# Placement of the low-order weight split in SBUF and the rule that frees a weight slot for the next load

A Trainium2 kernel in raw Bass, reviewed for correctness before it was run.

## The reference

~~~python
import jax, jax.numpy as jnp
from jax import lax
import numpy as np
D_MODEL = 1024
BATCH = 1
SEQ = 256
DEPTH = 2
N_META = 16
N_HEADS = 16
N_KV_HEADS = 4
HEAD_DIM = 64
GQA_GROUP = N_HEADS // N_KV_HEADS
WINDOW = 128
BLOCK = 128
FRONT_PAD = (-N_META) % BLOCK
POOL_WINDOWS = (2, 4, 8, 16)
N_POOL_GROUPS = len(POOL_WINDOWS)
POOL_GROUP_DIM = D_MODEL // 8
POOL_DIM = N_POOL_GROUPS * POOL_GROUP_DIM
Q_DIM = N_HEADS * HEAD_DIM
KV_DIM = N_KV_HEADS * HEAD_DIM
IN_COLS = POOL_DIM + Q_DIM + 2 * KV_DIM + 2 * D_MODEL
SPLITS = [POOL_DIM, POOL_DIM + Q_DIM, POOL_DIM + Q_DIM + KV_DIM,
          POOL_DIM + Q_DIM + 2 * KV_DIM, POOL_DIM + Q_DIM + 2 * KV_DIM + D_MODEL]
D_FF = ((8 * D_MODEL // 3 + 127) // 128) * 128
RMS_EPS = 1e-6
NEG_INF = -1e30
FFN1_PRE, FFN1_POST, MIX_PRE, MIX_POST, FFN2_PRE, FFN2_POST = range(6)
kernel_name = "hybrid_pool_swa_gated_macaron"
def rmsnorm(x, g):
    xf = x.astype(jnp.float32)
    y = xf * lax.rsqrt(jnp.mean(xf * xf, axis=-1, keepdims=True) + RMS_EPS)
    return (y * g.astype(jnp.float32)).astype(x.dtype)
def swiglu(x, w_in, w_out):
    gate, up = jnp.split(x @ w_in, 2, axis=-1)
    return (jax.nn.silu(gate) * up) @ w_out
def alibi_slopes():
    m = 2.0 ** (-8.0 * np.arange(1, N_HEADS + 1) / N_HEADS)
    return jnp.asarray(m, dtype=jnp.float32).reshape(N_KV_HEADS, GQA_GROUP)
def pool_mixer(u, w_grp, scale, w_proj):
    B, L, _ = u.shape
    ug = u.reshape(B, L, N_POOL_GROUPS, POOL_GROUP_DIM)
    cs = jnp.cumsum(ug.astype(jnp.float32), axis=1)
    cs = jnp.pad(cs, ((0, 0), (1, 0), (0, 0), (0, 0)))
    t1 = jnp.arange(1, L + 1, dtype=jnp.int32)[:, None]
    win = jnp.asarray(POOL_WINDOWS, dtype=jnp.int32)[None, :]
    lag = jnp.maximum(t1 - win, 0)
    lagged = cs[:, lag, jnp.arange(N_POOL_GROUPS)[None, :], :]
    count = jnp.minimum(t1, win).astype(jnp.float32)
    pooled = (cs[:, 1:] - lagged) / count[None, :, :, None]
    mixed = (pooled - ug.astype(jnp.float32)).astype(u.dtype)
    mixed = jnp.einsum('blgc,gcd->blgd', mixed, w_grp).reshape(B, L, POOL_DIM) * scale
    return mixed @ w_proj
def swa_attention(q, k, v, sinks):
    B, L = q.shape[0], q.shape[1]
    Lp = L + FRONT_PAD
    nb = Lp // BLOCK
    padf = lambda a: jnp.pad(a, ((0, 0), (FRONT_PAD, 0), (0, 0), (0, 0)))
    qb = padf(q).reshape(B, nb, BLOCK, N_KV_HEADS, GQA_GROUP, HEAD_DIM)
    kb = padf(k).reshape(B, nb, BLOCK, N_KV_HEADS, HEAD_DIM)
    vb = padf(v).reshape(B, nb, BLOCK, N_KV_HEADS, HEAD_DIM)
    shift = lambda a: jnp.concatenate([jnp.zeros_like(a[:, :1]), a[:, :-1]], axis=1)
    kk = jnp.concatenate([shift(kb), kb], axis=2)
    vv = jnp.concatenate([shift(vb), vb], axis=2)
    k_meta, v_meta = k[:, :N_META], v[:, :N_META]
    scale = HEAD_DIM ** -0.5
    s_band = jnp.einsum('bnqkgd,bnskd->bnkgqs', qb, kk,
                        preferred_element_type=jnp.float32) * scale
    s_meta = jnp.einsum('bnqkgd,bmkd->bnkgqm', qb, k_meta,
                        preferred_element_type=jnp.float32) * scale
    q_pos = jnp.arange(Lp, dtype=jnp.int32).reshape(nb, BLOCK)
    k_pos = (jnp.arange(nb, dtype=jnp.int32)[:, None] - 1) * BLOCK + jnp.arange(2 * BLOCK, dtype=jnp.int32)[None, :]
    dist = q_pos[:, :, None] - k_pos[:, None, :]
    band_ok = (dist >= 0) & (dist < WINDOW) & (k_pos[:, None, :] >= FRONT_PAD)
    alibi_d = jnp.where(k_pos[:, None, :] >= FRONT_PAD + N_META, dist, 0).astype(jnp.float32)
    slopes = alibi_slopes()
    bias_band = jnp.where(band_ok[:, None, None],
                          -slopes[None, :, :, None, None] * alibi_d[:, None, None],
                          NEG_INF)
    s_band = s_band + bias_band[None]
    meta_pos = FRONT_PAD + jnp.arange(N_META, dtype=jnp.int32)
    meta_ok = (q_pos[:, :, None] - meta_pos[None, None, :]) >= WINDOW
    s_meta = jnp.where(meta_ok[None, :, None, None], s_meta, NEG_INF)
    sink = sinks.astype(jnp.float32).reshape(N_KV_HEADS, GQA_GROUP)[None, None, :, :, None, None]
    sink = jnp.broadcast_to(sink, s_band.shape[:-1] + (1,))
    logits = jnp.concatenate([s_band, s_meta, sink], axis=-1)
    probs = jax.nn.softmax(logits, axis=-1).astype(v.dtype)
    p_band = probs[..., :2 * BLOCK]
    p_meta = probs[..., 2 * BLOCK:2 * BLOCK + N_META]
    out = (jnp.einsum('bnkgqs,bnskd->bnqkgd', p_band, vv)
           + jnp.einsum('bnkgqm,bmkd->bnqkgd', p_meta, v_meta))
    return out.reshape(B, Lp, Q_DIM)[:, FRONT_PAD:]
def setup_inputs(seed: int = 0) -> dict:
    key = jax.random.key(seed)
    ks = jax.random.split(key, 13)
    nrm = lambda k, shape, fan_in: jax.random.normal(k, shape, jnp.float32) * (fan_in ** -0.5)
    x = jax.random.normal(ks[0], (BATCH, SEQ, D_MODEL), jnp.float32)
    meta_tokens = jax.random.normal(ks[1], (N_META, D_MODEL), jnp.float32)
    norm_g = 1.0 + 0.05 * jax.random.normal(ks[2], (DEPTH, 6, D_MODEL), jnp.float32)
    ffn_w_in = nrm(ks[3], (DEPTH, 2, D_MODEL, 2 * D_FF), D_MODEL)
    ffn_w_out = nrm(ks[4], (DEPTH, 2, D_FF, D_MODEL), D_FF)
    w_in = nrm(ks[5], (DEPTH, D_MODEL, IN_COLS), D_MODEL)
    pool_w_grp = nrm(ks[6], (DEPTH, N_POOL_GROUPS, POOL_GROUP_DIM, POOL_GROUP_DIM), POOL_GROUP_DIM)
    pool_scale = 1.0 + 0.05 * jax.random.normal(ks[7], (DEPTH, POOL_DIM), jnp.float32)
    w_pool_proj = nrm(ks[8], (DEPTH, POOL_DIM, D_MODEL), POOL_DIM)
    sinks = 0.5 * jax.random.normal(ks[9], (DEPTH, N_HEADS), jnp.float32)
    w_attn_proj = nrm(ks[10], (DEPTH, Q_DIM, D_MODEL), Q_DIM)
    w_o = nrm(ks[11], (DEPTH, D_MODEL, D_MODEL), D_MODEL)
    return {"x": x, "meta_tokens": meta_tokens, "norm_g": norm_g,
            "ffn_w_in": ffn_w_in, "ffn_w_out": ffn_w_out, "w_in": w_in,
            "pool_w_grp": pool_w_grp, "pool_scale": pool_scale,
            "w_pool_proj": w_pool_proj, "sinks": sinks,
            "w_attn_proj": w_attn_proj, "w_o": w_o}
def reference(x, meta_tokens, norm_g, ffn_w_in, ffn_w_out, w_in, pool_w_grp,
              pool_scale, w_pool_proj, sinks, w_attn_proj, w_o):
    B = x.shape[0]
    meta = jnp.broadcast_to(meta_tokens.astype(x.dtype)[None], (B, N_META, D_MODEL))
    h = jnp.concatenate([meta, x], axis=1)
    L = h.shape[1]
    for l in range(DEPTH):
        g = norm_g[l]
        h = h + 0.5 * rmsnorm(swiglu(rmsnorm(h, g[FFN1_PRE]), ffn_w_in[l, 0], ffn_w_out[l, 0]), g[FFN1_POST])
        hn = rmsnorm(h, g[MIX_PRE])
        u_pool, q, k, v, gate_pool, gate_attn = jnp.split(hn @ w_in[l], SPLITS, axis=-1)
        y_pool = pool_mixer(u_pool, pool_w_grp[l], pool_scale[l], w_pool_proj[l])
        attn = swa_attention(q.reshape(B, L, N_HEADS, HEAD_DIM),
                             k.reshape(B, L, N_KV_HEADS, HEAD_DIM),
                             v.reshape(B, L, N_KV_HEADS, HEAD_DIM), sinks[l])
        y_attn = attn @ w_attn_proj[l]
        merged = jax.nn.sigmoid(gate_pool) * y_pool + jax.nn.sigmoid(gate_attn) * y_attn
        h = h + rmsnorm(merged @ w_o[l], g[MIX_POST])
        h = h + 0.5 * rmsnorm(swiglu(rmsnorm(h, g[FFN2_PRE]), ffn_w_in[l, 1], ffn_w_out[l, 1]), g[FFN2_POST])
    return h[:, N_META:]
_drawn_inputs = setup_inputs
def setup_inputs(seed=0):
    import zlib
    import numpy as np
    out = dict(_drawn_inputs(seed))
    spreads = {}
    factors = {'sinks': 5.523}
    for name, (base, spread) in spreads.items():
        noise = np.random.default_rng([zlib.crc32(name.encode()), seed]).standard_normal(out[name].shape)
        drawn = base * np.exp(spread * noise) if base else spread * noise
        out[name] = __import__('jax').numpy.asarray(drawn.astype(out[name].dtype))
    for name, factor in factors.items():
        out[name] = (out[name] * factor).astype(out[name].dtype)
    return out
~~~

## The kernel before

This version passed the check below.

Parts that the change does not touch are left out, as marked.

~~~python
from contextlib import ExitStack
import numpy as np
import concourse.bass as bass
from concourse import mybir
F32 = mybir.dt.float32
F32R = mybir.dt.float32r
ALU = mybir.AluOpType
ACT = mybir.ActivationFunctionType
AX_X = mybir.AxisListType.X
ds = bass.ds
P = 128
D = 1024
SEQ = 256
META = 16
T = META + SEQ
DEPTH = 2
HEADS, KV_HEADS, DH = 16, 4, 64
WINDOW = 128
POOL_WINDOWS = (2, 4, 8, 16)
GROUPS = len(POOL_WINDOWS)
POOL_DIM = GROUPS * P
Q_DIM = HEADS * DH
KV_DIM = KV_HEADS * DH
FF = ((8 * D // 3 + 127) // 128) * 128
EPS = 1e-6
KD = D // P
KF = FF // P
UW = 2 * P
RING = 4
OUT_K = (6, 5, 6, 5)
OUT_K0 = (0, 6, 11, 17)
B1, B2 = slice(META, META + P), slice(META + P, T)
BAND = T + META + P
FAR = 1e33
PAD = POOL_WINDOWS[-1]
U_FFN_IN = (0, 66)
U_FFN_OUT = (22, 88)
U_K, U_V, U_Q, U_POOL, U_GATE, U_PP, U_AP, U_WO = 38, 39, 40, 44, 46, 54, 58, 62
UNITS = 104
N_IN, N_OUT = FF * 2 // UW, 16
assert N_IN == 22 and sum(OUT_K) == KF and UNITS % RING == 0
T_FFN_IN, T_FFN_OUT = (0, 108), (44, 152)
T_KV, T_Q, T_POOL, T_GATE, T_PP, T_AP, T_WO = 52, 56, 64, 68, 84, 92, 100
TILES = 160
F_FFN_IN, F_FFN_OUT = (0, 54), (22, 76)
F_KV, F_Q, F_POOL, F_GATE, F_PP, F_AP, F_WO = 26, 28, 32, 34, 42, 46, 50
FINISHERS = 80
FFN_LAG = 8
TR0 = FFN_LAG - 4
NORMS = 6
def slopes():
    return [2.0 ** (-8.0 * (h + 1) / HEADS) for h in range(HEADS)]
def head_at(i):
    tile, side = divmod(i, 2)
    group, t = divmod(tile, 4)
    return 8 * group + 4 * side + t
def kv_at(i):
    tile, side = divmod(i, 2)
    return 2 * (tile // 4) + side
def unit_k(u):
    for first in U_FFN_OUT:
        if first <= u < first + N_OUT:
            return OUT_K[(u - first) % 4]
    return GROUPS if U_PP <= u < U_AP else KD
def unit_dmas(u):
    return 2 if U_Q <= u < U_POOL else 4 if U_AP <= u < U_WO else 1
SLOT_DMAS = [sum(unit_dmas(u) for u in range(s, UNITS, RING)) for s in range(RING)]
def landed_at(u, layer, more=0):
    upto = sum(unit_dmas(v) for v in range(u % RING, u + 1, RING))
    return (layer * SLOT_DMAS[u % RING] + upto + more) * 16
def trunk(nc, x, meta_tokens, norm_g, ffn_w_in, ffn_w_out, w_in, pool_w_grp, pool_scale, w_pool_proj,
          sinks, w_attn_proj, w_o, geometry, out):
    with ExitStack() as ctx:
        def sb(name, shape, dt=F32):
            return ctx.enter_context(nc.sbuf_tensor(name, shape, dt))
        def sem(name):
            return ctx.enter_context(nc.semaphore(name))
        raw = sb("raw", [P, RING, KD * UW])
        w_hi = sb("w_hi", [P, RING, KD * UW], F32R)
        w_lo = sb("w_lo", [P, RING, KD * UW], F32R)
        h = sb("h", [P, KD, T])
        x_hi = sb("x_hi", [P, KD, T], F32R)
        x_lo = sb("x_lo", [P, KD, T], F32R)
        y = sb("y", [P, KD, T])
        sq = sb("sq", [P, 2, T])
        acc = sb("acc", [P, T])
        r = sb("r", [P, T])
        tmp = sb("tmp", [P, 2, PAD + T])
        var = sb("var", [P, 4])
        rt = sb("rt", [P, 4])
        half = sb("half", [P, 4])
        ident = sb("ident", [P, P])
        ones = sb("ones", [P, 1])
        g_all = sb("g_all", [P, DEPTH * NORMS * KD + DEPTH * GROUPS])
        g_cur = sb("g_cur", [P, NORMS * KD])
        half_g = sb("half_g", [P, KD])
        g_next = sb("g_next", [P, KD])
        scale_cur = sb("scale_cur", [P, GROUPS])
        sink_all = sb("sink_all", [P, DEPTH * HEADS])
        sink_cur = sb("sink_cur", [P, HEADS])
        geo = sb("geo", [P, BAND + META + GROUPS * PAD])
        distance = geo[:, 0:BAND]
        causal0 = geo[0:META, BAND:BAND + META]
        ramp = geo[:, BAND + META:].rearrange("p (g t) -> p g t", g=GROUPS)
        def sizes(items):
            return sum(-(-int(np.prod(s[1:])) * 4 // 32) * 32 for _, s, _ in items)
        ffn_items = [("hid_hi", [P, KF, T], F32R), ("hid_lo", [P, KF, T], F32R), ("gate_r", [P, 2, T], F32),
                     ("silu", [P, 2, T], F32), ("up_r", [P, 2, T], F32), ("hid_f", [P, 2, T], F32)]
        mix_items = [("kT", [P, 2, T], F32), ("v_tok", [P, 2, KV_DIM], F32), ("v_meta", [META, KV_DIM], F32),
                     ("v_pair", [4 * META, 2, P], F32),
                     ("gates", [P, 2 * KD, T], F32), ("pool_u", [P, GROUPS, PAD + T], F32),
                     ("z_hi", [P, GROUPS, T], F32R),
                     ("z_lo", [P, GROUPS, T], F32R), ("o_hi", [P, KD, T], F32R), ("o_lo", [P, KD, T], F32R),
                     ("s", [P, 3, BAND], F32), ("pT", [P, 2, 3 * P], F32), ("pT_meta", [4 * META, 2, 2 * P], F32),
                     ("s0", [32, HEADS, 32], F32), ("stats0", [META, 4, HEADS], F32),
                     ("stats", [P, 3, 8], F32), ("w_grp", [P, GROUPS, P], F32)]
        arena_bytes = max(sizes(ffn_items), sizes(mix_items))
        arena = sb("arena", [P, arena_bytes // 4])
        base = nc.sbuf_base - arena_bytes
        def place(items):
            at, placed = base, []
            for name, shape, dt in items:
                placed.append(nc.alloc_sbuf_tensor_at(name, shape, dt, offset=at))
                at += sizes([(name, shape, dt)])
            return placed
        hid_hi, hid_lo, gate_r, silu, up_r, hid_f = place(ffn_items)
        (kT, v_tok, v_meta, v_pair, gates, pool_u, z_hi, z_lo, o_hi, o_lo, s_buf, pT, pT_meta, s0, stats0,
         stats, w_grp) = place(mix_items)
        win = tmp
        vT_pair = tmp[:, :, 0:P]
        p_meta = acc
        p0T = sq[0:32].rearrange("p a t -> p (a t)")[:, 0:HEADS * 32].rearrange("p (h k) -> p h k", h=HEADS)
        qT = y
        vT = gates[:, 2 * KD - 2:2 * KD, :]
        first_x = gates[:, 0:8, :].rearrange("p a t -> p (a t)")[:, 0:2 * D].rearrange("p (b d) -> p b d", b=2)
        first_meta = gates[0:META, 8:12, :].rearrange("p a t -> p (a t)")[:, 0:D]
        n_rows = DEPTH * NORMS * KD + DEPTH * GROUPS
        first_rows = gates[0:n_rows, 12, 0:P]
        out_sb = gates[:, 0:8, :].rearrange("p a t -> p (a t)")[:, 0:2 * D].rearrange("p (b d) -> p b d", b=2)
        bank = [ctx.enter_context(nc.psum_tensor(f"bank{b}", [P, 512], F32)) for b in range(8)]
        score_bank = (bank[2], bank[3])
        pT_bank, pTm_bank, o_bank, small = bank[4], bank[5], bank[6], bank[7]
        warm = o_bank
        S_SUM, S_BC = 0, 128
        inputs_in = sem("inputs_in")
        second_half_in = sem("second_half_in")
        geo_in = sem("geo_in")
        raw_landed = [sem(f"raw_landed{s}") for s in range(RING)]
        w_grp_in = sem("w_grp_in")
        out_stored = sem("out_stored")
        consts = sem("consts")
        hi_done = sem("hi_done")
        lo_done = sem("lo_done")
        unit_done = sem("unit_done")
        first_done = sem("first_done")
        tile_read = sem("tile_read")
        layer_consts = sem("layer_consts")
        first_T = sem("first_T")
        rows_read = sem("rows_read")
        h_ready = sem("h_ready")
        even_h_ready = sem("even_h_ready")
        odd_h_ready = sem("odd_h_ready")
        t_ready = sem("t_ready")
        xhi_ready = sem("xhi_ready")
        xlo_ready = sem("xlo_ready")
        sq_done = sem("sq_done")
        acc_done = sem("acc_done")
        ssq_done = sem("ssq_done")
        var_ready = sem("var_ready")
        rt_ready = sem("rt_ready")
        bcast_done = sem("bcast_done")
        r_ready = sem("r_ready")
        silu_done = sem("silu_done")
        hf_ready = sem("hf_ready")
        hid_hi_ready = sem("hid_hi_ready")
        hid_ready = sem("hid_ready")
        v_spread = sem("v_spread")
        v_turned = sem("v_turned")
        v_ready = sem("v_ready")
        s0_done = sem("s0_done")
        s0_step = sem("s0_step")
        s0_exp = sem("s0_exp")
        score_done = sem("score_done")
        biased = sem("biased")
        row_max = sem("row_max")
        neg_max = sem("neg_max")
        exp_done = sem("exp_done")
        den_ready = sem("den_ready")
        inv_ready = sem("inv_ready")
        p_ready = sem("p_ready")
        pT_done = sem("pT_done")
        pT_ready = sem("pT_ready")
        o_done = sem("o_done")
        ohi_ready = sem("ohi_ready")
        olo_ready = sem("olo_ready")
        tanh_done = sem("tanh_done")
        win_step = sem("win_step")
        win_done = sem("win_done")
        mixed_ready = sem("mixed_ready")
        grp_done = sem("grp_done")
        zhi_ready = sem("zhi_ready")
        zlo_ready = sem("zlo_ready")
        merged = sem("merged")
        final_T = sem("final_T")
        out_ready = sem("out_ready")
        out_late = sem("out_late")
        def split_parts(u, halves=False):
            s, n = u % RING, unit_k(u) * UW
            if not U_Q <= u < U_POOL:
                cuts = (0, n // 2, n) if halves else (0, n)
                return [(raw[:, s, a:b], w_hi[:, s, a:b], w_lo[:, s, a:b]) for a, b in zip(cuts, cuts[1:])]
            from_raw = raw[:, s, :].rearrange("p (k s t c) -> p t k s c", s=2, t=2, c=DH)
            to_hi, to_lo = (w[:, s, :].rearrange("p (k t s c) -> p t k s c", s=2, t=2, c=DH) for w in (w_hi, w_lo))
            return [(from_raw[:, t], to_hi[:, t], to_lo[:, t]) for t in range(2)]
        block = ctx.enter_context(nc.Block())
        WIN_STEPS = sum(g + 2 for g in range(GROUPS))
        @block.sync
        def _(sp):
            sp.dma_start(first_x[:, :, 0:D // 2], x[0, :, 0:D // 2].rearrange("(b p) d -> p b d", b=2)
                         ).then_inc(inputs_in, 16)
            sp.dma_start(first_meta, meta_tokens).then_inc(inputs_in, 16)
            sp.dma_start(first_rows[0:DEPTH * NORMS * KD, :], norm_g.rearrange("l n (k p) -> (l n k) p", p=P)
                         ).then_inc(inputs_in, 16)
            sp.dma_start(first_rows[DEPTH * NORMS * KD:n_rows, :], pool_scale.rearrange("l (g p) -> (l g) p", p=P)
                         ).then_inc(inputs_in, 16)
            sp.dma_start(first_x[:, :, D // 2:D], x[0, :, D // 2:D].rearrange("(b p) d -> p b d", b=2)
                         ).then_inc(second_half_in, 16)
            def slot_free(u, l, more=0):
                sp.wait_ge(lo_done, l * UNITS + u + 1 + more)
            def load(u, src, dst=None):
                s = u % RING
                to = raw[:, s, 0:unit_k(u) * UW].rearrange("p (k c) -> p k c", c=UW) if dst is None else dst
                sp.dma_start(to, src).then_inc(raw_landed[s], 16)
            def ffn_loads(l, f):
                w1 = ffn_w_in[ds(l, 1), f].rearrange("o (k p) n -> p (o k) n", p=P)
                w2 = ffn_w_out[ds(l, 1), f].rearrange("o (k p) n -> p (o k) n", p=P)
                u0 = U_FFN_IN[f]
                for j in range(2):
                    slot_free(u0 + j, l)
                    load(u0 + j, w1[:, :, j * FF:j * FF + UW])
                with sp.Fori(0, N_IN - 5, 4) as i:
                    for j in range(4):
                        slot_free(u0 + 2 + j, l, i)
                        load(u0 + 2 + j, w1[:, :, ds(i * (UW // 2) + (UW * (1 + j // 2) + j % 2 * FF), UW)])
                u0 = U_FFN_OUT[f]
                with sp.Fori(0, N_OUT - 3, 4) as i:
                    for j in range(4):
                        slot_free(u0 + j, l, i)
                        load(u0 + j, w2[:, OUT_K0[j]:OUT_K0[j] + OUT_K[j], ds(i * (UW // 4), UW)])
            with sp.Fori(0, DEPTH) as l:
                ffn_loads(l, 0)
                w = w_in[ds(l, 1)].rearrange("o (k p) n -> p (o k) n", p=P)
                q0, k0 = POOL_DIM, POOL_DIM + Q_DIM
                v0, g0 = k0 + KV_DIM, k0 + 2 * KV_DIM
                for u in range(U_K, U_PP):
                    slot_free(u, l)
                    if u == U_POOL:
                        sp.wait_ge(unit_done, l * UNITS + U_K + RING)
                        sp.dma_start(w_grp[:, :, :], pool_w_grp[ds(l, 1)].rearrange("o g c d -> c (o g) d")
                                     ).then_inc(w_grp_in, 16)
                    if U_Q <= u < U_POOL:
                        c = q0 + (8 * ((u - U_Q) // 2) + 2 * ((u - U_Q) % 2)) * DH
                        to = raw[:, u % RING, :].rearrange("p (k s c) -> p k s c", s=2, c=P)
                        for side in range(2):
                            load(u, w[:, :, c + side * 4 * DH:c + side * 4 * DH + P], to[:, :, side, :])
                    else:
                        c = (k0 if u == U_K else v0 if u == U_V else (u - U_POOL) * UW if u < U_GATE
                             else g0 + (u - U_GATE) * UW)
                        load(u, w[:, :, c:c + UW])
                wp = w_pool_proj[ds(l, 1)].rearrange("o (k p) n -> p (o k) n", p=P)
                for m in range(4):
                    slot_free(U_PP + m, l)
                    load(U_PP + m, wp[:, :, m * UW:(m + 1) * UW])
                wa = w_attn_proj[ds(l, 1)].rearrange("o (g s t f) n -> g s f (o t) n", g=2, s=2, t=4)
                for m in range(4):
                    u = U_AP + m
                    slot_free(u, l)
                    to = raw[:, u % RING, :].rearrange("p (g t c) -> p g t c", g=2, t=4)
                    for g in range(2):
                        for side in range(2):
                            load(u, wa[g, side, :, :, m * UW:(m + 1) * UW], to[side * DH:(side + 1) * DH, g])
                wo = w_o[ds(l, 1)].rearrange("o (k p) n -> p (o k) n", p=P)
                for m in range(4):
                    slot_free(U_WO + m, l)
                    load(U_WO + m, wo[:, :, m * UW:(m + 1) * UW])
                ffn_loads(l, 1)
            for half_d in range(2):
                for b in range(2):
                    if half_d == 1 and b == 1:
                        sp.wait_ge(out_late, 1)
                    else:
                        sp.wait_ge(out_ready, 2 * half_d + b + 1)
                    c = slice(half_d * (D // 2), (half_d + 1) * (D // 2))
                    sp.dma_start(out[0, b * P:(b + 1) * P, c], out_sb[:, b, c]).then_inc(out_stored, 16)
            sp.wait_ge(out_stored, 16 * 4)
        @block.tensor
        def _(pe):
            pe.sem_inc(unit_done, RING)
            pe.sem_inc(ssq_done, 1)
            def weights(u, k, mt):
                s = u % RING
                return [w[:, s, k * UW + mt * P:k * UW + (mt + 1) * P] for w in (w_hi, w_lo)]
            def products(ps, w, a_hi, a_lo, start, stop, t0):
                pe.matmul(ps[:, t0:T], w[0], a_hi[:, t0:T], start=start, stop=False)
                pe.matmul(ps[:, t0:T], w[0], a_lo[:, t0:T], start=False, stop=False)
                return pe.matmul(ps[:, t0:T], w[1], a_hi[:, t0:T], start=False, stop=stop)
            def unit_split(u, l, more=0):
                pe.wait_ge(lo_done, l * UNITS + u + RING + 1 + more)
            def tile_free(t, l, lag, more=0):
                pe.wait_ge(tile_read, l * TILES + t - lag + 1 + TR0 + more)
            def deep_pair(u, l, a_hi, a_lo, operand_ready, extra=None, t=None, t0=0):
                unit_split(u, l)
                unit_split(u + 1, l)
                for k in range(KD):
                    operand_ready(k)
                    for c in range(4):
                        if k == 0 and t is not None:
                            tile_free(t + c, l, 4)
                        if k == KD - 1 and c == 0 and extra is not None:
                            extra()
                        last = products(bank[c], weights(u + c // 2, k, c % 2), a_hi[:, k, :], a_lo[:, k, :],
                                        k == 0, k == KD - 1, t0)
                        if k == KD - 1:
                            last.then_inc(first_done if c % 2 == 0 else unit_done, 1)
            def pair_in_turn(u, l, a_hi, a_lo, operand_ready, extra):
                for c in range(2):
                    unit_split(u + c, l)
                    for k in range(KD):
                        if c == 0:
                            operand_ready(k)
                        elif k == KD - 1:
                            extra()
                        for mt in range(2):
                            last = products(bank[2 * c + mt], weights(u + c, k, mt), a_hi[:, k, :], a_lo[:, k, :],
                                            k == 0, k == KD - 1, 0)
                            if k == KD - 1:
                                last.then_inc(first_done if mt == 0 else unit_done, 1)
            def unit_tile(u, l, mt, b, nk, a_hi, a_lo, t0=0):
                for k in range(nk):
                    last = products(bank[b], weights(u, k, mt), a_hi[:, k, :], a_lo[:, k, :], k == 0, k == nk - 1, t0)
                last.then_inc(first_done if mt == 0 else unit_done, 1)
            def unit(u, l, t, banks, lag, nk, a_hi, a_lo, more=0, more_t=0, t0=0):
                unit_split(u, l, more)
                for mt in range(2):
                    tile_free(t + mt, l, lag, more_t)
                    unit_tile(u, l, mt, banks[mt], nk, a_hi, a_lo, t0)
            def sum_squares(q, l):
                n = l * NORMS + q
                if q % 2 == 1:
                    pe.wait_ge(r_ready, l * 3 + q // 2 + 1)
                for part in range(3):
                    if part == 0:
                        pe.wait_ge(acc_done, (n + 1) * (KD - 3))
                    else:
                        pe.wait_ge(sq_done, (n + 1) * KD + part - 2)
                    src = acc[:, :] if part == 0 else sq[:, part - 1, :]
                    for b in range(3):
                        m = min(P, T - b * P)
                        last = pe.matmul(small[0:m, S_SUM + b:S_SUM + b + 1], src[:, b * P:b * P + m], ones[:, 0:1],
                                         start=(part == 0 and b == 0), stop=(part == 2), skip_group_check=True)
                last.then_inc(ssq_done, 1)
            def keep_warm(n):
                for _ in range(n):
                    pe.matmul(warm[:, 0:P], ident[:, :], ident[:, :], start=True, stop=True)
            def spread_rms(q, l):
                pe.wait_ge(rt_ready, l * NORMS + q + 1)
                for b in range(3):
                    n = min(P, T - b * P)
                    last = pe.matmul(small[:, S_BC + b * P:S_BC + b * P + n], rt[0:n, b:b + 1].to_broadcast([n, P]),
                                     ident[0:n, 0:n], start=True, stop=True)
                last.then_inc(bcast_done, 1)
            def x_tile(n, l):
                pe.wait_ge(xlo_ready, l * 4 * KD + n + 1)
            def ffn(f, l, t0=0):
                u0, tile0 = U_FFN_IN[f], T_FFN_IN[f]
                first_pair = (u0, l, x_hi, x_lo, lambda k: x_tile((0, 3 * KD)[f] + k, l), lambda: sum_squares(4 * f, l))
                if f == 0:
                    with pe.If(l < 1):
                        pair_in_turn(*first_pair)
                    with pe.Else():
                        deep_pair(*first_pair)
                else:
                    deep_pair(*first_pair, t0=t0)
                spread_rms(4 * f, l)
                with pe.Fori(0, (N_IN - 2) // 4) as i:
                    for j in range(4):
                        banks, lag = (((4, 5), FFN_LAG), ((2, 3), 4), ((0, 1), FFN_LAG), ((2, 3), 4))[j]
                        unit(u0 + 2 + j, l, tile0 + 4 + 2 * j, banks, lag, KD, x_hi, x_lo, i * 4, i * 8, t0)
                u0, tile0 = U_FFN_OUT[f], T_FFN_OUT[f]
                with pe.Fori(0, N_OUT // 8) as i:
                    for u in range(8):
                        pair, j = divmod(u, 4)
                        unit_split(u0 + u, l, i * 8)
                        pe.wait_ge(hid_ready, l * 2 * KF + f * KF + OUT_K0[j] + OUT_K[j])
                        for mt in range(2):
                            if j == 0:
                                tile_free(tile0 + 2 * pair + mt, l, 4, i * 4)
                            for k in range(OUT_K[j]):
                                kk = OUT_K0[j] + k
                                last = products(bank[2 * pair + mt], weights(u0 + u, k, mt), hid_hi[:, kk, :],
                                                hid_lo[:, kk, :], kk == 0, kk == KF - 1, t0)
                            if mt == 0 and j == 3:
                                last.then_inc(first_done, 1)
                        last.then_inc(unit_done, 1)
                sum_squares(4 * f + 1, l)
                keep_warm(WARM_RMS)
                spread_rms(4 * f + 1, l)
                keep_warm(WARM_X)
            def turn_v(l):
                for j in range(2):
                    for b, blk in enumerate((B1, B2)):
                        pe.transpose(pT_bank[:, b * KV_DIM + j * P:b * KV_DIM + (j + 1) * P], vT[:, j, blk], ident[:, :])
                for j in range(2):
                    pe.transpose(pTm_bank[:, j * P:(j + 1) * P], vT[:, j, 0:P], ident[:, :])
                pe.wait_ge(v_spread, l + 1)
                for j in range(2):
                    last = pe.transpose(pTm_bank[:, KV_DIM + j * P:KV_DIM + (j + 1) * P], vT_pair[:, j, :], ident[:, :])
                last.then_inc(v_turned, 1)
            def rows(i):
                return slice((i % 2) * DH, (i % 2) * DH + DH)
            def scores0(l):
                for i in range(HEADS):
                    last = pe.matmul((o_bank, small)[i % 2][0:META, i // 2 * META:(i // 2 + 1) * META], qT[rows(i), i // 2, 0:META],
                                     kT[rows(i), i // 8, 0:META], start=True, stop=True)
                last.then_inc(s0_done, 1)
            def scores(i, l):
                if i >= 2:
                    pe.wait_ge(biased, l * HEADS + i - 1)
                sc = score_bank[i % 2]
# ... lines 430 to 544 left out
        def _(act):
            act.sem_inc(silu_done, 2)
            def split_hi(u, l, more=0):
                act.wait_ge(raw_landed[u % RING], landed_at(u, l, more))
                act.wait_ge(unit_done, l * UNITS + u + 1 + (more * 4))
                for w, hi, _ in split_parts(u):
                    last = act.activation(hi, w, ACT.Copy)
# ... lines 552 to 559 left out
            def last_square(n, last_bank, used):
                square(n, KD - 1, last_bank[:, 0:T], unit_done, used)
            def x_high(columns, h_before, k):
                act.wait_ge(h_ready, h_before + k + 1)
                act.activation(x_hi[:, k, :], h[:, k, :], ACT.Copy, scale=columns[:, k:k + 1]).then_inc(xhi_ready, 1)
            def pre_norm(n, columns, h_before):
                for k in range(KD):
                    x_high(columns, h_before, k)
                    square(n, k, h[:, k, :], h_ready, h_before + k + 1)
            def silus(f, l, pair, more=0):
                for j in range(2):
                    act.wait_ge(tile_read, l * TILES + T_FFN_IN[f] + 4 * pair + j + 1 + TR0 + more * 4)
                    act.wait_ge(hf_ready, l * 2 * KF + f * KF + 2 * pair + j + 1 + more * 2)
                    act.activation(silu[:, j, :], gate_r[:, j, :], ACT.Silu).then_inc(silu_done, 1)
            def ffn(f, l):
# ... lines 575 to 588 left out
                def out_squares(i):
# ... lines 590 to 592 left out
                    if i == 3:
                        last_square(l * NORMS + 4 * f + 1, bank[3], l * UNITS + u0 + N_OUT + RING)
                for i in range(3):
                    for j in range(4):
# ... lines 597 to 646 left out
            with act.Fori(0, DEPTH) as l:
# ... lines 648 to 693 left out
                square(l * NORMS + 3, 6, y[:, 6, :], tile_read, l * TILES + T_WO + 6 + 1 + TR0)
                last_square(l * NORMS + 3, bank[3], l * UNITS + U_WO + 4 + RING)
                pre_norm(l * NORMS + 4, g_cur[:, 4 * KD:5 * KD], l * 3 * KD + 2 * KD)
                ffn(1, l)
# ... lines 698 to 704 left out
        def _(dve):
            dve.sem_inc(lo_done, RING)
            dve.sem_inc(tile_read, TR0)
            def split_lo(u, l, more=0):
                dve.wait_ge(hi_done, l * UNITS + u + 1 + more)
                for w, hi, lo in split_parts(u):
                    last = dve.tensor_tensor(lo, w, hi.bitcast(F32), ALU.subtract)
                last.then_inc(lo_done, 1)
            def split_lo_between(u, l, between):
                dve.wait_ge(hi_done, l * UNITS + u + 1)
                (w, hi, lo), (w2, hi2, lo2) = split_parts(u, halves=True)
                dve.tensor_tensor(lo, w, hi.bitcast(F32), ALU.subtract)
                between()
                dve.tensor_tensor(lo2, w2, hi2.bitcast(F32), ALU.subtract).then_inc(lo_done, 1)
            def tile_done(u, fin, l, mt, more_u=0, more_f=0):
                if mt == 0:
                    dve.wait_ge(first_done, l * FINISHERS + fin + 1 + more_f)
                else:
                    dve.wait_ge(unit_done, l * UNITS + u + RING + 1 + more_u)
            def layer_columns(l):
                dve.wait_ge(geo_in, 32)
# ... lines 726 to 1112 left out
Q_BANKS = ((4, 5), (0, 1), (2, 3), (0, 1))
WARM_RMS, WARM_X = 5, 8
WINDOW_STEPS = (0, 2, 4, 6)
MIX_STEPS = (1, 3, 5, 7)
GROUP_STEPS = (3, 5, 7, 9)
S0_STEPS, S0_SHIFTED = 10, 5
def geometry_table():
# ... lines 1120 to 1128 left out
    parts.append(np.tile(np.concatenate([w / np.minimum(t, w) for w in POOL_WINDOWS])[None], (P, 1)))
    return np.concatenate(parts, axis=1).astype(np.float32)
_INS = ["x", "meta_tokens", "norm_g", "ffn_w_in", "ffn_w_out", "w_in", "pool_w_grp", "pool_scale",
        "w_pool_proj", "sinks", "w_attn_proj", "w_o"]
def kernel(**inputs):
# ... lines 1134 to 1137 left out
    for name in _INS + ["geometry"]:
        a = geometry_table() if name == "geometry" else np.ascontiguousarray(inputs[name])
        arrays[f"in_{name}"] = a
        args.append(nc.dram_tensor(f"in_{name}", a.shape, F32, kind="ExternalInput").ap())
    args.append(nc.dram_tensor("out_h", (1, SEQ, D), F32, kind="ExternalOutput").ap())
# ... lines 1143 to 1146 left out
~~~

## The change

Each weight unit is loaded as float32 into `raw`, then split into a rounded high part `w_hi` and a remainder `w_lo` for three-product float32r matmuls. The change places `w_lo` on the same bytes as `raw`, so the subtraction that forms the remainder replaces the raw weights, saving 32 KiB per partition. Because a ring slot now holds live matmul operands until the tensor engine has used them, the loader waits on `unit_done` instead of `lo_done` before it fills the slot again.

~~~diff
--- before.py
+++ after.py
@@ -75,10 +75,10 @@
             return ctx.enter_context(nc.sbuf_tensor(name, shape, dt))
         def sem(name):
             return ctx.enter_context(nc.semaphore(name))
         raw = sb("raw", [P, RING, KD * UW])
+        w_lo = nc.alloc_sbuf_tensor_at("w_lo", [P, RING, KD * UW], F32R, offset=nc.sbuf_base - RING * KD * UW * 4)
         w_hi = sb("w_hi", [P, RING, KD * UW], F32R)
-        w_lo = sb("w_lo", [P, RING, KD * UW], F32R)
         h = sb("h", [P, KD, T])
         x_hi = sb("x_hi", [P, KD, T], F32R)
         x_lo = sb("x_lo", [P, KD, T], F32R)
         y = sb("y", [P, KD, T])
@@ -225,9 +225,9 @@
                          ).then_inc(inputs_in, 16)
             sp.dma_start(first_x[:, :, D // 2:D], x[0, :, D // 2:D].rearrange("(b p) d -> p b d", b=2)
                          ).then_inc(second_half_in, 16)
             def slot_free(u, l, more=0):
-                sp.wait_ge(lo_done, l * UNITS + u + 1 + more)
+                sp.wait_ge(unit_done, l * UNITS + u + 1 + more)
             def load(u, src, dst=None):
                 s = u % RING
                 to = raw[:, s, 0:unit_k(u) * UW].rearrange("p (k c) -> p k c", c=UW) if dst is None else dst
                 sp.dma_start(to, src).then_inc(raw_landed[s], 16)
~~~

## The check

The check is the build for the chip, then a run in the instruction-level simulator with its race detector on. The run must end, and the outputs must be finite and agree with the reference within bounds. The ways it can end:

A. it passes
B. a data race: two accesses to the same memory (SBUF, PSUM or DRAM) that nothing orders, a PSUM bank conflict among them
C. a semaphore race: a wait that different increments can meet, or an increment or clear that is not ordered with a wait and can change what the wait sees
D. deadlock or hang: instructions wait on each other for ever, whether the build finds the cycle, the simulator stops, or the run times out
E. NaN or inf turns up in an output or on the way
F. wrong values: finite, but they differ from the reference by more than the check allows
G. a read of memory that was never written or still holds another tile's data, or an access out of bounds
H. the build refuses the kernel: no space, an operand or instruction that the hardware rules do not allow, or a check of the builder such as low-precision accumulation
I. the chip stops the program with an error

## The review, before the run

**Placement.** `raw` takes 4·8·256·4 = 32768 bytes per partition. `nc.sbuf_base - RING * KD * UW * 4`, taken just after `raw` is allocated, is the start of `raw`. The arena uses the same idiom (`base = nc.sbuf_base - arena_bytes`). Total space shrinks and alignment is unchanged. The build looks safe.

**Slot reuse.** `pe.sem_inc(unit_done, RING)` starts the count at 4.
- After unit u-4 of layer l, the count is l·104 + u + 1, exactly what `slot_free` waits for.
- Units 0 to 3 pass on the initial 4.
- In the `Fori` loops `i` advances by 4, which matches four units per trip.
- Only the tensor engine increments `unit_done`, once per unit, on the unit's last matmul. Both `w_lo` and `w_hi` have been read by then.
- The chain hi_done → lo_done → matmul → unit_done also covers the older reads of `raw`.

**Deadlock.** The load of u now waits for unit u-4 on the tensor engine. `split_hi` already waits for the same value (`act.wait_ge(unit_done, l * UNITS + u + 1 + (more * 4))`). `deep_pair` needs two units at once and the ring holds four. The `w_grp` load waits for count l·104+42, and the preceding `slot_free(U_POOL)` already requires l·104+45. No cycle; the cost is less prefetch.

**In-place subtraction, ordinary units.** `split_parts` gives identical ranges for raw, hi and lo. `dve.tensor_tensor(lo, w, hi.bitcast(F32), ALU.subtract)` then reads and writes the same element. With `halves=True` the two ranges are disjoint. The scalar engine's read of raw precedes it through `dve.wait_ge(hi_done, ...)`. Safe.

**In-place subtraction, query units 40 to 43.** Here the split also permutes. The source is `"p (k s t c) -> p t k s c"` and the destination is `"p (k t s c) -> p t k s c"`, with c=64. Within each 256-column row of k:

| part | reads raw at | writes lo at |
|---|---|---|
| t=0 | 0–63, 128–191 | 0–63, 64–127 |
| t=1 | 64–127, 192–255 | 128–191, 192–255 |

Part t=0 writes columns 64–127, which are the raw (s=0, t=1) weights that part t=1 still has to read. With separate buffers this overlap did not exist. Now two successive Vector instructions have a read after write on the same bytes.

In `split_lo` nothing stands between them: the loop issues both, and only `last.then_inc(lo_done, 1)` signals. `split_lo_between` also puts no increment on its first subtraction, but there `boundary` stands between the two subtractions, and Vector waits in it for the `t_ready` increments of its own later instructions.

The Trainium skill's "VectorE: DVE Perf Modes" page states that queue order and the pipeline drain do not make such a same-engine read-after-write safe without a semaphore. The kernel seems to respect this elsewhere: `acc_done` counts `KD - 3` increments per norm although the tensor engine waits only for the total. That suggests each add waits for the one before. A race detector working on addresses should report this pair.

**Values, if the pair were let through.** Adding a wait would not repair the result. The raw weights at 64–127 would already be replaced by the remainder of (s=1, t=0). Part t=1 would then form about 0 − hi for (s=0, t=1). The three products `hi·x_hi + hi·x_lo + lo·x_hi` nearly cancel, so heads 1, 3, 9 and 11 get queries near zero. That is a finite, large error, but it shows only at the final comparison, after the race report.

**Other points.** `w_lo` remains a float32r tensor written by the Vector engine, so operand dtype is unchanged. Only the first `unit_k(u) * UW` columns are read, so there is no uninitialised read. PSUM use is untouched.

**Least trust:** the two-part `split_parts` result for `U_Q <= u < U_POOL`, consumed in place by `split_lo`. The remaining doubt is whether the detector counts two accesses from one engine as unordered.

A 4%, B 70%, C 2%, D 2%, E 1%, F 18%, G 1%, H 2%, I 0%

Forecast: B.

## The result

The version read memory that it had not written, or went out of bounds.

~~~text
RuntimeError: Attempt to read data for sbuf tensor raw (id: 6) accessed memory that's potentially conflicting with
  - w_lo_49 (line 79, 
~~~

## The repair

A later version passed the same check. Against the failing version:

~~~diff
--- before.py
+++ after.py
@@ -57,32 +57,33 @@
 def kv_at(i):
     tile, side = divmod(i, 2)
     return 2 * (tile // 4) + side
 def unit_k(u):
     for first in U_FFN_OUT:
         if first <= u < first + N_OUT:
             return OUT_K[(u - first) % 4]
     return GROUPS if U_PP <= u < U_AP else KD
 def unit_dmas(u):
-    return 2 if U_Q <= u < U_POOL else 4 if U_AP <= u < U_WO else 1
+    return 4 if U_Q <= u < U_POOL or U_AP <= u < U_WO else 1
 SLOT_DMAS = [sum(unit_dmas(u) for u in range(s, UNITS, RING)) for s in range(RING)]
 def landed_at(u, layer, more=0):
     upto = sum(unit_dmas(v) for v in range(u % RING, u + 1, RING))
     return (layer * SLOT_DMAS[u % RING] + upto + more) * 16
 def trunk(nc, x, meta_tokens, norm_g, ffn_w_in, ffn_w_out, w_in, pool_w_grp, pool_scale, w_pool_proj,
           sinks, w_attn_proj, w_o, geometry, out):
     with ExitStack() as ctx:
         def sb(name, shape, dt=F32):
             return ctx.enter_context(nc.sbuf_tensor(name, shape, dt))
         def sem(name):
             return ctx.enter_context(nc.semaphore(name))
-        raw = sb("raw", [P, RING, KD * UW])
-        w_lo = nc.alloc_sbuf_tensor_at("w_lo", [P, RING, KD * UW], F32R, offset=nc.sbuf_base - RING * KD * UW * 4)
+        raw = [sb(f"raw{s}", [P, KD * UW]) for s in range(RING)]
+        w_lo = [nc.alloc_sbuf_tensor_at(f"w_lo{s}", [P, KD * UW], F32R, offset=nc.sbuf_base - (RING - s) * KD * UW * 4)
+                for s in range(RING)]
         w_hi = sb("w_hi", [P, RING, KD * UW], F32R)
         h = sb("h", [P, KD, T])
         x_hi = sb("x_hi", [P, KD, T], F32R)
         x_lo = sb("x_lo", [P, KD, T], F32R)
         y = sb("y", [P, KD, T])
         sq = sb("sq", [P, 2, T])
         acc = sb("acc", [P, T])
         r = sb("r", [P, T])
         tmp = sb("tmp", [P, 2, PAD + T])
@@ -200,42 +201,38 @@
         grp_done = sem("grp_done")
         zhi_ready = sem("zhi_ready")
         zlo_ready = sem("zlo_ready")
         merged = sem("merged")
         final_T = sem("final_T")
         out_ready = sem("out_ready")
         out_late = sem("out_late")
         def split_parts(u, halves=False):
             s, n = u % RING, unit_k(u) * UW
-            if not U_Q <= u < U_POOL:
-                cuts = (0, n // 2, n) if halves else (0, n)
-                return [(raw[:, s, a:b], w_hi[:, s, a:b], w_lo[:, s, a:b]) for a, b in zip(cuts, cuts[1:])]
-            from_raw = raw[:, s, :].rearrange("p (k s t c) -> p t k s c", s=2, t=2, c=DH)
-            to_hi, to_lo = (w[:, s, :].rearrange("p (k t s c) -> p t k s c", s=2, t=2, c=DH) for w in (w_hi, w_lo))
-            return [(from_raw[:, t], to_hi[:, t], to_lo[:, t]) for t in range(2)]
+            cuts = (0, n // 2, n) if halves else (0, n)
+            return [(raw[s][:, a:b], w_hi[:, s, a:b], w_lo[s][:, a:b]) for a, b in zip(cuts, cuts[1:])]
         block = ctx.enter_context(nc.Block())
         WIN_STEPS = sum(g + 2 for g in range(GROUPS))
         @block.sync
         def _(sp):
             sp.dma_start(first_x[:, :, 0:D // 2], x[0, :, 0:D // 2].rearrange("(b p) d -> p b d", b=2)
                          ).then_inc(inputs_in, 16)
             sp.dma_start(first_meta, meta_tokens).then_inc(inputs_in, 16)
             sp.dma_start(first_rows[0:DEPTH * NORMS * KD, :], norm_g.rearrange("l n (k p) -> (l n k) p", p=P)
                          ).then_inc(inputs_in, 16)
             sp.dma_start(first_rows[DEPTH * NORMS * KD:n_rows, :], pool_scale.rearrange("l (g p) -> (l g) p", p=P)
                          ).then_inc(inputs_in, 16)
             sp.dma_start(first_x[:, :, D // 2:D], x[0, :, D // 2:D].rearrange("(b p) d -> p b d", b=2)
                          ).then_inc(second_half_in, 16)
             def slot_free(u, l, more=0):
                 sp.wait_ge(unit_done, l * UNITS + u + 1 + more)
             def load(u, src, dst=None):
                 s = u % RING
-                to = raw[:, s, 0:unit_k(u) * UW].rearrange("p (k c) -> p k c", c=UW) if dst is None else dst
+                to = raw[s][:, 0:unit_k(u) * UW].rearrange("p (k c) -> p k c", c=UW) if dst is None else dst
                 sp.dma_start(to, src).then_inc(raw_landed[s], 16)
             def ffn_loads(l, f):
                 w1 = ffn_w_in[ds(l, 1), f].rearrange("o (k p) n -> p (o k) n", p=P)
                 w2 = ffn_w_out[ds(l, 1), f].rearrange("o (k p) n -> p (o k) n", p=P)
                 u0 = U_FFN_IN[f]
                 for j in range(2):
                     slot_free(u0 + j, l)
                     load(u0 + j, w1[:, :, j * FF:j * FF + UW])
                 with sp.Fori(0, N_IN - 5, 4) as i:
@@ -254,34 +251,36 @@
                 v0, g0 = k0 + KV_DIM, k0 + 2 * KV_DIM
                 for u in range(U_K, U_PP):
                     slot_free(u, l)
                     if u == U_POOL:
                         sp.wait_ge(unit_done, l * UNITS + U_K + RING)
                         sp.dma_start(w_grp[:, :, :], pool_w_grp[ds(l, 1)].rearrange("o g c d -> c (o g) d")
                                      ).then_inc(w_grp_in, 16)
                     if U_Q <= u < U_POOL:
                         c = q0 + (8 * ((u - U_Q) // 2) + 2 * ((u - U_Q) % 2)) * DH
-                        to = raw[:, u % RING, :].rearrange("p (k s c) -> p k s c", s=2, c=P)
-                        for side in range(2):
-                            load(u, w[:, :, c + side * 4 * DH:c + side * 4 * DH + P], to[:, :, side, :])
+                        to = raw[u % RING][:, :].rearrange("p (k t s c) -> p k t s c", s=2, t=2, c=DH)
+                        for t in range(2):
+                            for side in range(2):
+                                at = c + (side * 4 + t) * DH
+                                load(u, w[:, :, at:at + DH], to[:, :, t, side, :])
                     else:
                         c = (k0 if u == U_K else v0 if u == U_V else (u - U_POOL) * UW if u < U_GATE
                              else g0 + (u - U_GATE) * UW)
                         load(u, w[:, :, c:c + UW])
                 wp = w_pool_proj[ds(l, 1)].rearrange("o (k p) n -> p (o k) n", p=P)
                 for m in range(4):
                     slot_free(U_PP + m, l)
                     load(U_PP + m, wp[:, :, m * UW:(m + 1) * UW])
                 wa = w_attn_proj[ds(l, 1)].rearrange("o (g s t f) n -> g s f (o t) n", g=2, s=2, t=4)
                 for m in range(4):
                     u = U_AP + m
                     slot_free(u, l)
-                    to = raw[:, u % RING, :].rearrange("p (g t c) -> p g t c", g=2, t=4)
+                    to = raw[u % RING][:, :].rearrange("p (g t c) -> p g t c", g=2, t=4)
                     for g in range(2):
                         for side in range(2):
                             load(u, wa[g, side, :, :, m * UW:(m + 1) * UW], to[side * DH:(side + 1) * DH, g])
                 wo = w_o[ds(l, 1)].rearrange("o (k p) n -> p (o k) n", p=P)
                 for m in range(4):
                     slot_free(U_WO + m, l)
                     load(U_WO + m, wo[:, :, m * UW:(m + 1) * UW])
                 ffn_loads(l, 1)
             for half_d in range(2):
@@ -293,19 +292,20 @@
                     c = slice(half_d * (D // 2), (half_d + 1) * (D // 2))
                     sp.dma_start(out[0, b * P:(b + 1) * P, c], out_sb[:, b, c]).then_inc(out_stored, 16)
             sp.wait_ge(out_stored, 16 * 4)
         @block.tensor
         def _(pe):
             pe.sem_inc(unit_done, RING)
             pe.sem_inc(ssq_done, 1)
             def weights(u, k, mt):
                 s = u % RING
-                return [w[:, s, k * UW + mt * P:k * UW + (mt + 1) * P] for w in (w_hi, w_lo)]
+                c = slice(k * UW + mt * P, k * UW + (mt + 1) * P)
+                return [w_hi[:, s, c], w_lo[s][:, c]]
             def products(ps, w, a_hi, a_lo, start, stop, t0):
                 pe.matmul(ps[:, t0:T], w[0], a_hi[:, t0:T], start=start, stop=False)
                 pe.matmul(ps[:, t0:T], w[0], a_lo[:, t0:T], start=False, stop=False)
                 return pe.matmul(ps[:, t0:T], w[1], a_hi[:, t0:T], start=False, stop=stop)
             def unit_split(u, l, more=0):
                 pe.wait_ge(lo_done, l * UNITS + u + RING + 1 + more)
             def tile_free(t, l, lag, more=0):
                 pe.wait_ge(tile_read, l * TILES + t - lag + 1 + TR0 + more)
             def deep_pair(u, l, a_hi, a_lo, operand_ready, extra=None, t=None, t0=0):
~~~

## Which parts matter

Each of these was run through the same check:

- only the part of the repair at lines 66 to 66 (from `return 2 if U_Q <= u < U_POOL else 4 if U_AP <= u < U_WO else 1`) of the failing version: deadlocked ("DeadlockException: Deadlock detected! / simulate(): machine quiescent with 42 timeline(s) still parked — deadlock: /   core 0 I-10356: parked on SemWait { wait: SyncWait { sync_type: semaphore, id: 127, ant_name: Some("var_ready"), wait_mode: sem_ge_reg, wait_value: None, wait_reg: Some("Pool_tmp_10321") }, receive_overhead_ns: 35 }")
- only the part of the repair at lines 209 to 214 (from `if not U_Q <= u < U_POOL:`) of the failing version: was refused by the build ("AssertionError: activation partition size mismatch: AP[0] has 128 partitions, AP[1] has 4 partitions /   line 1139, in kernel: trunk(nc, *args) /   line 540, in trunk: @block.scalar")
- only the part of the repair at lines 232 to 232 (from `to = raw[:, s, 0:unit_k(u) * UW].rearrange("p (k c) -> p k c", c=UW) i`) of the failing version: was refused by the build ("AssertionError: in_.size() = 262144, out.size() = 8192 in_.shape = (128, 8, 256), out.shape = (4, 8, 256) /   line 217, in trunk: @block.sync /   line 251, in _: ffn_loads(l, 0)")
- only the part of the repair at lines 263 to 265 (from `to = raw[:, u % RING, :].rearrange("p (k s c) -> p k s c", s=2, c=P)`) of the failing version: was refused by the build ("AssertionError: in_.size() = 65536, out.size() = 2048 in_.shape = (128, 8, 64), out.shape = (4, 8, 64) /   line 1145, in kernel: trunk(nc, *args) /   line 217, in trunk: @block.sync")
- only the part of the repair at lines 278 to 302 (from `to = raw[:, u % RING, :].rearrange("p (g t c) -> p g t c", g=2, t=4)`) of the failing version: was refused by the build ("IndexError: slice (Some(0), Some(64), None) for dimension 0 is out of range [0, 4] for [4, 2, 4, 256] /   line 1144, in kernel: trunk(nc, *args) /   line 217, in trunk: @block.sync")
- the repair without its part at lines 66 to 66 (from `return 2 if U_Q <= u < U_POOL else 4 if U_AP <= u < U_WO else 1`) of the failing version: read memory that it had not written, or went out of bounds ("RuntimeError: Attempt to read data for sbuf tensor raw0 (id: 6) accessed memory that's potentially conflicting with /   - w_lo0_49 (line 79, ")

## Why

**The fault.** The change puts `w_lo` on the bytes of `raw`. That is harmless only if every raw value is read before its place is overwritten.

For ordinary units `split_parts` gives the same range for raw, hi and lo, so `dve.tensor_tensor(lo, w, hi.bitcast(F32), ALU.subtract)` works element by element in place.

For query units 40 to 43 it permutes. The source is `"p (k s t c) -> p t k s c"` and the destination is `"p (k t s c) -> p t k s c"`. Per row of 256 columns:
- Part t=0 reads 0–63 and 128–191, and writes 0–127.
- Part t=1 then reads 64–127 and 192–255.

Columns 64–127 now belong to `w_lo`. They hold the remainder of (s=1, t=0) instead of the raw weights of (s=0, t=1).

The simulator refuses a Vector instruction's read of bytes that were last written through another tensor, and the message has that shape: a read through `raw`, in conflict with `w_lo_49`. In the printed code the first unit whose subtractions do this is unit 40.

**What the runs of parts show.** Line 66 alone keeps `raw` and `w_lo` as whole four-slot tensors.
- For slot 0, units 0 to 36 account for ten DMAs, so `landed_at(40, 0)` becomes (10+4)·16 = 224.
- The loader still issues two DMAs for unit 40, which reach 192.
- The scalar engine waits for 224 before it can split unit 40. The next load of that slot, unit 44, comes later in the loader and waits for `unit_done` at 45. That count needs unit 40 to be finished, so neither can move.

The run ended in a deadlock (the printed line names only a wait on `var_ready`), not in a refused read. The in-place splits of units 0 to 39 had therefore passed with the whole tensors. Aliasing as such, and one tensor spanning four slots, did not trigger the refusal. The evidence points to the query units.

**What cures it.** Three parts belong together:
- The new `split_parts` uses one layout for raw, hi and lo.
- The query loads put the permutation into four DMAs, with `to[:, :, t, side, :]`.
- `unit_dmas` returns 4 for these units.

Each Vector subtraction now writes every remainder onto the very raw element it was formed from, so this is a real cure.

The count is needed for the new loads. Without it the run failed with `raw0` against `w_lo0`. There the wait for unit 40 is 192 while its loads bring 224, so slot 0 can be read before all of it has landed. The wait for unit 44 is 208, which unit 40's own loads already satisfy. Which of the two reads was refused is not shown.

**What has nothing to do with it.** The lists `raw[s]` and `w_lo[s]`, and the edits of indexing in `load`, the attention-projection load and `weights`, follow from making one tensor per slot. The other single-part runs were refused by the build because they index a tensor that is not yet a list, so they say nothing about the fault. The same repair with whole tensors should do; not run.

**Not settled.** The printed message is cut off and names no instruction. Whether the race detector would also have reported the two subtractions is not shown.

## On a chip

Yes: by the code, the raw weights of one head per query unit (heads 1, 3, 9 and 11) are overwritten before the second subtraction reads them, so those queries come out nearly zero with no error. The Trainium skill's page "VectorE: DVE Perf Modes" adds that back-to-back Vector instructions without a semaphore may also see some bytes stale, so the damage could vary in part. No chip run is shown.

## The review in hindsight

The review named the cause, the permuting two-part split of the query units, but chose B with 70% and gave G 1%.

The review also never asked whether the read itself is allowed. Its only check on that side was "Only the first `unit_k(u) * UW` columns are read, so there is no uninitialised read", which covers unwritten bytes but not bytes now held by another tensor.

The review's own table showed the answer. Part t=0 writes columns 64–127 through `w_lo`, and part t=1 reads them through `raw`. That is a read of another tensor's data whatever the order of the two instructions, and adding a wait would not change it, as the review itself said about the values.

## What to carry to other kernels

When an output is laid over its input, compare the read and write patterns of every instruction, not just the two buffers' extents: a permuting copy split into parts can destroy input that a later part needs. If an element can be overwritten before its last read, move the permutation elsewhere, here into the load. When a load is cut into more DMAs, change the expected semaphore count with it: here a count too high deadlocked and a count too low ended in a refused read. In SBUF, a Vector instruction's read through one tensor name of bytes last written through another is refused by the simulator as a bad read, even when the two instructions are ordered.
